# A change to a kernel

A Trainium2 kernel in raw Bass. Each change is traced through the code before it is run; then its result is given, and at the end why.

## The inputs

From the reference program:

~~~python
D_MODEL = 2048
BATCH = 1
SEQ = 256
DEPTH = 1
CHUNK = 64
ROPE_THETA = 10000.0
NORM_EPS = 1e-6
NEG_INF = -1e30
SWA_WINDOW = 128
SWA_WIN_CHUNKS = SWA_WINDOW // CHUNK
SWA_HEADS = 16
SWA_KV_HEADS = 4
SWA_HEAD_DIM = 64
SWA_WIDTH = SWA_HEADS * SWA_HEAD_DIM
MLA_HEADS = 8
MLA_Q_RANK = 512
MLA_KV_RANK = 512
MLA_NOPE_DIM = 128
MLA_ROPE_DIM = 64
MLA_V_DIM = 128
MLA_QK_DIM = MLA_NOPE_DIM + MLA_ROPE_DIM
MLA_WIDTH = MLA_HEADS * MLA_V_DIM
Q_BLOCK = 128
MIX_WIDTH = SWA_WIDTH + MLA_WIDTH
IN_SIZES = (SWA_WIDTH, SWA_KV_HEADS * SWA_HEAD_DIM, SWA_KV_HEADS * SWA_HEAD_DIM,
            MLA_Q_RANK, MLA_KV_RANK, MLA_ROPE_DIM)
IN_COLS = 1024 + 256 + 256 + 512 + 512 + 64
D_FF = 5632
MAX_OFFSET_CHUNKS = 1024
kernel_name = "hybrid_swa_sink_mla_macaron_layer"
_drawn_inputs = setup_inputs
def setup_inputs(seed: int = 0) -> dict:
    key = jax.random.key(seed)
    ks = jax.random.split(key, 32)
    f32 = jnp.float32
    def w(k, shape, fan_in):
        return jax.random.normal(k, shape, f32) * (fan_in ** -0.5)
    def gain(k, n):
        return 1.0 + 0.05 * jax.random.normal(k, (DEPTH, n), f32)
    x = jax.random.normal(ks[0], (BATCH, SEQ, D_MODEL), f32)
    offsets = jax.random.randint(ks[1], (BATCH, 1), 0, MAX_OFFSET_CHUNKS, dtype=jnp.int32) * CHUNK
    positions = (offsets + jnp.arange(SEQ, dtype=jnp.int32)[None, :]).astype(jnp.int32)
    return {
        "x": x,
        "positions": positions,
        "g_pre_ffn1": gain(ks[2], D_MODEL),
        "w_gate1": w(ks[3], (DEPTH, D_MODEL, D_FF), D_MODEL),
        "w_up1": w(ks[4], (DEPTH, D_MODEL, D_FF), D_MODEL),
        "w_down1": w(ks[5], (DEPTH, D_FF, D_MODEL), D_FF),
        "g_post_ffn1": gain(ks[6], D_MODEL),
        "g_pre_mix": gain(ks[7], D_MODEL),
        "w_in": w(ks[8], (DEPTH, D_MODEL, IN_COLS), D_MODEL),
        "attn_sinks": 0.5 * jax.random.normal(ks[9], (DEPTH, SWA_HEADS), f32),
        "g_q_a": gain(ks[10], MLA_Q_RANK),
        "w_q_b": w(ks[11], (DEPTH, MLA_Q_RANK, MLA_HEADS * MLA_QK_DIM), MLA_Q_RANK),
        "g_kv_a": gain(ks[12], MLA_KV_RANK),
        "w_kv_b": w(ks[13], (DEPTH, MLA_KV_RANK, MLA_HEADS * (MLA_NOPE_DIM + MLA_V_DIM)), MLA_KV_RANK),
        "g_out_a": gain(ks[14], SWA_WIDTH),
        "g_out_b": gain(ks[15], MLA_WIDTH),
        "w_out": w(ks[16], (DEPTH, MIX_WIDTH, D_MODEL), MIX_WIDTH),
        "g_post_mix": gain(ks[17], D_MODEL),
        "g_pre_ffn2": gain(ks[18], D_MODEL),
        "w_gate2": w(ks[19], (DEPTH, D_MODEL, D_FF), D_MODEL),
        "w_up2": w(ks[20], (DEPTH, D_MODEL, D_FF), D_MODEL),
        "w_down2": w(ks[21], (DEPTH, D_FF, D_MODEL), D_FF),
        "g_post_ffn2": gain(ks[22], D_MODEL),
        "g_final": gain(ks[23], D_MODEL),
    }
def setup_inputs(seed=0):
    import zlib
    import numpy as np
    out = dict(_drawn_inputs(seed))
    spreads = {}
    factors = {'attn_sinks': 8.0, 'g_post_ffn2': 3.582}
    for name, (base, spread) in spreads.items():
        noise = np.random.default_rng([zlib.crc32(name.encode()), seed]).standard_normal(out[name].shape)
        drawn = base * np.exp(spread * noise) if base else spread * noise
        out[name] = __import__('jax').numpy.asarray(drawn.astype(out[name].dtype))
    for name, factor in factors.items():
        out[name] = (out[name] * factor).astype(out[name].dtype)
    return out
~~~

## The kernel

This version passes the check below. Parts that the changes do not touch are left out, as marked.

~~~python
from contextlib import ExitStack
import numpy as np
import concourse.bass as bass
from concourse import mybir
F32 = mybir.dt.float32
F32R = mybir.dt.float32r
BF16 = mybir.dt.bfloat16
I32 = mybir.dt.int32
ALU = mybir.AluOpType
ACT = mybir.ActivationFunctionType
AX = mybir.AxisListType
P = 128
D = 2048
TOK = 256
NT = TOK // P
FF = 5632
CHUNK = 64
EPS = 1e-6
NEG = -1e30
COLS = 512
KT = 2
SLOTS = 4
KD = D // P
KF = FF // P
UP_UNITS = KD // KT
GU_UNITS = 2 * UP_UNITS
FCH = FF // COLS
DN_UNITS = KF // KT
DCH = D // COLS
QH, KVH, HD = 16, 4, 64
GRP = QH // KVH
MH, NOPE, ROPE_D, VD = 8, 128, 64, 128
QKD = NOPE + ROPE_D
RANK = 512
HALF = HD // 2
SWA_SCALE = HD ** -0.5
MLA_SCALE = QKD ** -0.5
COL_Q, COL_KV, COL_CQ, COL_CKV, COL_KR = 0, 1024, 1536, 2048, 2560
GAINS = [("g_pre_ffn1", 16), ("g_pre_mix", 16), ("g_pre_ffn2", 16), ("g_q_a", 4), ("g_kv_a", 4),
         ("g_out_a", 8), ("g_out_b", 8)]
GAIN_AT = {}
# ... lines 42 to 45 left out
GAIN_ROWS = _n
GAIN_1 = GAINS[0][1]
TWO_PI = 6.2831850
INV_TWO_PI_80 = 192406520023089232379658
INV_TWO_PI = [float(INV_TWO_PI_80 >> at & (1 << 12) - 1) * 2.0 ** (at - 80) for at in (66, 54, 42, 30, 18)]
MIX = {}
def _mix_chunks():
    m = 0
    names = ["q0", "q1", "kv", "kr", "cq", "ckv", "qb0", "qb1", "qb2", "kvb0", "kvb1", "kvb2", "kvb3",
             "oa0", "oa1", "oa2", "oa3", "ob0", "ob1", "ob2", "ob3"]
    for i, name in enumerate(names):
        units = 1 if name == "kr" else (RANK // P // KT if name[:2] in ("qb", "kv") and name[-1].isdigit()
                                        else 4 if name[:2] in ("oa", "ob") else UP_UNITS)
        MIX[name] = dict(first=m, units=units, last=m + units - 1, pair=2 * ((i + 1) % 2), number=i)
        m += units
    return m
MIX_UNITS = _mix_chunks()
GROUPS = [
    ("qa0", 18, 20), ("qa1", 18, 20), ("qa2", 25, 27), ("qa3", 25, 27), ("ka0", 32, 34), ("ka1", 32, 34),
    ("kr", 35, 36), ("s0", 37, 38), ("cq0", 38, 39), ("s1", 39, 40), ("o0", 39, 40), ("cq1", 40, 41),
    ("s2", 41, 42), ("o1", 41, 42), ("s3", 43, 44), ("o2", 43, 44), ("s4", 45, 46), ("o3", 45, 46),
    ("ckv0", 45, 46), ("ckv1", 46, 47), ("s5", 47, 48), ("o4", 47, 48), ("oa0", 48, 49), ("s6", 49, 50),
    ("o5", 49, 50), ("oa1", 50, 51), ("s7", 51, 52), ("o6", 51, 52), ("qn0", 52, 53), ("o7", 53, 54),
    ("oa2", 53, 54), ("qn1", 54, 55), ("oa3", 55, 56), ("qn2", 55, 56), ("qn3", 56, 57), ("kn0", 56, 57),
    ("qr0", 57, 58), ("kn1", 57, 58), ("qr1", 58, 59), ("kn2", 59, 60), ("kn3", 60, 61), ("s8", 62, 63),
    ("s9", 64, 65), ("o8", 64, 65), ("s10", 65, 66), ("s11", 66, 67), ("o9", 66, 67), ("s12", 67, 68),
    ("o10", 67, 68), ("s13", 68, 69), ("o11", 68, 69), ("o12", 69, 70), ("ob0", 69, 70), ("o13", 70, 71),
    ("ob1", 70, 71), ("ob2", 71, 72), ("ob3", 72, 73)]
CUT_GROUPS = [n for n, _, _ in GROUPS if n[:2] in ("cq", "ck", "oa", "ob")]
STEPS = [("swa", s // NT, s % NT) for s in range(KVH * NT)]
STEPS += [("mla", 0, 0), ("mla", 4, 0), ("mla", 0, 1), ("mla", 2, 1), ("mla", 4, 1), ("mla", 6, 1)]
N_SWA = KVH * NT
SCORES_AT = [35, 37, 39, 41, 43, 45, 47, 49, 60, 62, 63, 64, 65, 66]
SOFTMAX_AFTER = [m + 1 for m in SCORES_AT]
def step_shape(s):
    kind, _, t = STEPS[s]
    return (2, 2 * P) if kind == "mla" and t == 1 else (4, P)
PRE = D // P // 2
HID = COLS // P // 2
G_PRE1, G_HID1 = 0, PRE
G_PREM = G_HID1 + HID * FCH
G_MIX = G_PREM + PRE
G_PRE2 = G_MIX + len(GROUPS)
G_HID2 = G_PRE2 + PRE
GROUP = {n: G_MIX + i for i, (n, _, _) in enumerate(GROUPS)}
C_PRE1, C_HID1 = 0, PRE
C_PREM = C_HID1 + HID * FCH
C_MIX = C_PREM + PRE
C_PRE2 = C_MIX + len(CUT_GROUPS)
C_HID2 = C_PRE2 + PRE
CUT = {n: C_MIX + i for i, n in enumerate(CUT_GROUPS)}
ACT_MOVES = {"q0": 12, "q1": 19, "kv": 27, "kr": 28, "qb0": 46, "qb1": 48, "qb2": 50, "kvb0": 52,
             "kvb1": 54, "kvb2": 56, "kvb3": 58, "oa0": 62, "oa1": 66, "oa2": 70, "oa3": 74}
ACT_MOVED = {n: i + 1 for i, n in enumerate(ACT_MOVES)}
DVE_MOVES = {"cq": 36, "ckv": 43, "ob0": 78, "ob1": 82, "ob2": 86}
DVE_MOVED = {"cq": 1, "ckv": 2, "ob0": 3, "ob1": 4, "ob2": 5, "ob3": 6}
RMS = {n: i + 1 for i, n in enumerate(["h1", "y1", "hm", "cq", "ckv", "a", "b", "ym", "h2", "y2", "hf"])}
H_GROUPS_AT = {"h1": {0: (0, 1), 1: (2,), 2: (3,), 3: (4,), 4: (5,), 5: (6,), 6: (7,)},
               "hm": {0: (0, 1), 1: (2, 3), 3: (4, 5), 5: (6, 7)}}
H_MOVED_AFTER = {"h1": {j: (j,) for j in range(8)}, "hm": {2: (0, 1), 3: (2, 3), 4: (4, 5), 5: (6,), 6: (7,)}}
H_SQUARED_AFTER = {7: 0, 8: 1}
RMS_PARTS = {9: (0, 1), 10: (2,), 11: (3,)}
H_GROUPS_AT["h2"], H_MOVED_AFTER["h2"] = H_GROUPS_AT["hm"], H_MOVED_AFTER["hm"]
PRE_GAIN = {"h1": "g_pre_ffn1", "hm": "g_pre_mix", "h2": "g_pre_ffn2"}
ROPED = {"q0": 1, "q1": 2, "ka": 3, "kr": 4, "qb": 5}
# ... lines 111 to 114 left out
    plan, unit, uses, last, slot = {}, 0, [0] * SLOTS, [None] * SLOTS, 0
    for name, layer, length, times in bodies:
        slots = [(slot + j) % SLOTS for j in range(length)]
# ... lines 118 to 130 left out
def build(nc, x, positions, gains, g_post_ffn1, g_post_mix, g_post_ffn2, g_final, w_gate1, w_up1,
          w_down1, w_gate2, w_up2, w_down2, w_in, w_q_b, w_kv_b, w_out, attn_sinks, inv_freq, out):
    ctx = ExitStack()
    with ctx:
        def sb(name, shape, dt=F32):
            return ctx.enter_context(nc.sbuf_tensor(name, shape, dt))
        def overlay(region, *groups):
            made, widest = {}, 0
            for group in groups:
                with ExitStack() as scope:
                    for name, shape, dt in group:
                        made[name] = scope.enter_context(nc.sbuf_tensor(name, shape, dt))
                widest = max(widest, sum(int(np.prod(s[1:])) * (2 if d == BF16 else 4) for _, s, d in group))
            sb(region, [P, widest // 4])
            return made
        def sem(name):
            return ctx.enter_context(nc.semaphore(name))
        h = sb("h", [P, NT, D])
        w_raw = sb("w_raw", [P, SLOTS, KT * COLS])
        w_hi = sb("w_hi", [P, SLOTS, KT * COLS], F32R)
        w_lo = sb("w_lo", [P, SLOTS, KT * COLS], F32R)
        y = sb("y", [P, NT, D])
        glu = sb("glu", [P, 2, COLS])
        ident = sb("ident", [P, P])
        gain = sb("gain", [P, GAIN_ROWS])
        stat = sb("stat", [P, 108])
# ... lines 157 to 165 left out
        xT_hi, xT_lo, post_gain, v_mla, final_gain = (
            two[k] for k in ("xT_hi", "xT_lo", "post_gain", "v_mla", "final_gain"))
# ... lines 168 to 179 left out
        kaT, v_shift, kr, kr_dup, krT, q_rope, qnT, qrT = (
            one[k] for k in ("kaT", "v_shift", "kr", "kr_dup", "krT", "q_rope", "qnT", "qrT"))
# ... lines 182 to 195 left out
        bank = ctx.enter_context(nc.psum_tensor("bank", [P, 8, 512], F32))
        SSQ_Y, SSQ_H, RS_Y, RS_H = 0, 8, 10, 12
        SSQ_C, RS_C = 14, 18
        SSQ_A, RS_A, SSQ_B, RS_B = 22, 24, 26, 28
        MX, NM, DS, SUM_Y = 32, 36, 40, 44
        SUM, ESK, RD = 60, 76, 92
        raw_loaded = [sem(f"raw_loaded{s}") for s in range(SLOTS)]
        hi_ready, lo_ready, units_used = sem("hi_ready"), sem("lo_ready"), sem("units_used")
# ... lines 204 to 210 left out
        group_done, group_hi, group_moved = sem("group_done"), sem("group_hi"), sem("group_moved")
# ... lines 212 to 216 left out
        act_moved, dve_moved, latent_squared = sem("act_moved"), sem("dve_moved"), sem("latent_squared")
# ... lines 218 to 222 left out
        mix0 = plan["mix", 1]["n0"]
# ... lines 224 to 230 left out
        def group_bank(g):
            return 4 + g % 2
        def columns(w, k0, col):
            return w[k0 * P:(k0 + KT) * P, bass.ds(col, COLS)].rearrange("(k p) n -> p k n", p=P)
        def mix_source(name, u):
            if name == "kr":
                return w_in[:, COL_KR:COL_KR + ROPE_D].rearrange("(k p) n -> p k n", p=P)
            j = int(name[-1]) if name[-1].isdigit() else 0
            at = {"q0": COL_Q, "q1": COL_Q + COLS, "kv": COL_KV, "cq": COL_CQ, "ckv": COL_CKV}
            if name in at:
                return columns(w_in, KT * u, at[name])
            if name[:2] == "qb":
                return columns(w_q_b, KT * u, COLS * j)
            if name[:3] == "kvb":
                return columns(w_kv_b, KT * u, COLS * j)
            return columns(w_out, KT * u + (8 if name[:2] == "ob" else 0), COLS * j)
# ... lines 247 to 249 left out
            def load(b, j, source, c=0):
                s, back = b["slots"][j], b["back"][j]
                if back is not None:
                    sp.wait_ge(lo_ready, b["length"] * c + b["n0"] + j - back + 1)
                dst = w_raw[:, s, :].rearrange("p (k n) -> p k n", n=source.shape[2])
                sp.dma_start(dst, source).then_inc(raw_loaded[s], 16)
            def load_x(q):
                cols = slice(COLS * q, COLS * (q + 1))
                sp.dma_start(h[:, :, cols], x[:, cols].rearrange("(t p) n -> p t n", p=P)).then_inc(x_loaded[q], 16)
            def load_gain(i):
                g, n = gains[i]
                at = GAIN_AT[GAINS[i][0]]
                dst = gain_rows_1 if i == 0 else gain_rows_2[at - GAIN_1:at - GAIN_1 + n, :]
                sp.dma_start(dst, g.rearrange("(k p) -> k p", p=P)).then_inc(gains_loaded[min(i, 1)], 16)
# ... lines 264 to 267 left out
                def load_gate_up(b, col, c=0):
                    for j in range(GU_UNITS):
                        load(b, j, columns(w_gate if j < UP_UNITS else w_up, KT * (j % UP_UNITS), col), c)
                        if b["n0"] == 0 and j < 3:
                            load_x(j + 1)
                        if b["n0"] == 0 and 3 <= j < 3 + len(gains) - 1:
                            load_gain(j - 2)
# ... lines 275 to 314 left out
        def _(act):
            def cut_hi(b, j, c=0):
                s, back = b["slots"][j], b["back"][j]
                act.wait_ge(raw_loaded[s], 16 * b["per"][s] * c + 16 * (b["uses"][s] + j // SLOTS + 1))
                if back is not None:
                    act.wait_ge(units_used, b["length"] * c + b["n0"] + j - back + 1)
                nc.scalar.activation(w_hi[:, s, :], w_raw[:, s, :], ACT.Copy).then_inc(hi_ready, 1)
            def group_to_hi(g, dst, g0):
                act.wait_ge(group_done, g + 1)
                for k in range(2):
                    last = nc.scalar.activation(dst[:, k, :], bank[:, group_bank(g), TOK * k:TOK * (k + 1)],
                                                ACT.Copy, scale=gain[:, g0 + k:g0 + k + 1])
                last.then_inc(group_hi, 1)
            def h_to_xT_hi(what, g):
                group_to_hi(pre_group[what] + g, xT_hi[:, 2 * g:2 * g + 2, :], GAIN_AT[PRE_GAIN[what]] + 2 * g)
            def square_h(what, t):
                if what == "h1":
                    for q in range(4):
                        act.wait_ge(x_loaded[q], 16)
                else:
                    act.wait_ge(h_ready, h_count[what] + 4)
                last = nc.scalar.activation(y[:, t, :], h[:, t, :], ACT.Square,
                                            accum_out=stat[:, SSQ_H + t:SSQ_H + t + 1])
                if t == NT - 1:
                    last.then_inc(h_squared, 1)
            def silu(layer, c):
                act.wait_ge(units_used, GU_UNITS * c + up0[layer] + UP_UNITS)
                for t in range(NT):
                    last = nc.scalar.activation(glu[:, t, :], bank[:, t, :], ACT.Silu,
                                                scale=stat[:, RS_H + t:RS_H + t + 1])
                last.then_inc(silu_done, 1)
            def hidden_hi(layer, c):
                for g in range(HID):
                    act.wait_ge(group_done, HID * c + hid_group[layer] + g + 1)
                    src = bank[:, group_bank(hid_group[layer] + g), :].rearrange("p (k t) -> p k t", k=2)
                    nc.scalar.activation(hT_hi[:, bass.ds(4 * c + 2 * g, 2), :], src, ACT.Copy).then_inc(group_hi, 1)
            def square_y(layer, c):
                for t in range(NT):
                    if t == 0:
                        act.wait_ge(y_whole, c + DCH * (layer - 1) + 1)
                    else:
                        act.wait_ge(units_used, DN_UNITS * c + down0[layer] + DN_UNITS)
                    nc.scalar.activation(glu[:, t, :], bank[:, t, :], ACT.Square,
                                         accum_out=stat[:, bass.ds(SSQ_Y + 4 * t + c, 1)]).then_inc(y_squared, 1)
            def square_mix(i):
                act.wait_ge(dve_moved, DVE_MOVED[f"ob{i}"])
                for t in range(NT):
                    last = nc.scalar.activation(pT[:, t, :], glu[:, t, :], ACT.Square,
                                                accum_out=stat[:, SSQ_Y + 4 * t + i:SSQ_Y + 4 * t + i + 1])
                last.then_inc(y_squared, NT)
            def ffn(layer, before_it):
                b = plan["up_first", layer]
                for j in range(GU_UNITS):
# ... lines 368 to 374 left out
                    if j == 12:
                        if layer == 1:
                            act.wait_ge(gain_ready, 2)
                        act.wait_ge(rms_ready, RMS[f"h{layer}"])
                        silu(layer, 0)
                b = plan["up", layer]
# ... lines 381 to 388 left out
                for j in range(DN_UNITS):
# ... lines 390 to 392 left out
                    if j == 10 and layer == 1:
                        act.wait_ge(turns_ready, 1)
                        nc.scalar.activation(sin[:], turn[:, 6], ACT.Sin, scale=TWO_PI)
                        nc.scalar.activation(cos[:], turn[:, 7], ACT.Sin, scale=TWO_PI).then_inc(table_ready, 1)
# ... lines 397 to 402 left out
            def before_ffn1():
                act.wait_ge(gain_ready, 1)
            def before_ffn2():
                square_mix(3)
            def move(name, pieces, rs, need):
                act.wait_ge(units_used, mix0 + MIX[name]["last"] + 1)
                act.wait_ge(rms_ready, RMS[need])
                for t in range(NT):
                    for dst, col, n in pieces(t):
                        last = nc.scalar.activation(dst, bank[:, MIX[name]["pair"] + t, col:col + n], ACT.Copy,
                                                    scale=stat[:, rs + t:rs + t + 1])
                last.then_inc(act_moved, 1)
            def exps(s):
                kind, _, _ = STEPS[s]
                heads, keys = step_shape(s)
                act.wait_ge(max_ready, s + 1)
                if s >= 2:
                    act.wait_ge(group_done, GROUP[f"s{s - 2}"] + 1)
                for i in range(heads):
                    at = keys * (i // 2)
# ... lines 423 to 431 left out
            for j in range(MIX_UNITS):
                cut_hi(b, j)
                if j == 2:
                    square_y(1, DCH - 1)
                for g in H_MOVED_AFTER["hm"].get(j, ()):
                    h_to_xT_hi("hm", g)
                if j in H_SQUARED_AFTER:
                    square_h("hm", H_SQUARED_AFTER[j])
                for name, after in ACT_MOVES.items():
                    if after != j:
                        continue
                    i = int(name[-1]) if name[-1].isdigit() else 0
                    if name in ("q0", "q1"):
                        move(name, lambda t: [(q_raw[:, t, COLS * i:COLS * (i + 1)], 0, COLS)], RS_H, "hm")
                    elif name == "kv":
                        move(name, lambda t: [(kav[:, t, :], 0, COLS)], RS_H, "hm")
                    elif name == "kr":
                        move(name, lambda t: [(kr[:, t, :], 0, ROPE_D)], RS_H, "hm")
                    elif name[:2] == "qb":
                        move(name, lambda t: [(qb[:, t, COLS * i:COLS * (i + 1)], 0, COLS)], RS_C, "cq")
                    elif name[:3] == "kvb":
                        if i == 0:
                            act.wait_ge(scores_done, N_SWA)
                        move(name, lambda t: [(kn[:, t, 2 * i + e, :], 2 * P * e, P) for e in range(2)]
                             + [(v_mla[:, t, 2 * i + e, :], 2 * P * e + P, P) for e in range(2)], RS_C + 2, "ckv")
                    else:
                        if i == 0:
                            act.wait_ge(group_done, GROUP["qr1"] + 1)
                        move(name, lambda t: [(y[:, t, COLS * i:COLS * (i + 1)], 0, COLS)], RS_A, "a")
                if j in (37, 44):
                    i = int(j == 44)
                    act.wait_ge(dve_moved, i + 1)
                    for t in range(NT):
                        col = SSQ_C + 2 * i + t
# ... lines 466 to 482 left out
                if j in (54, 55):
                    t = j - 54
                    act.wait_ge(group_moved, GROUP[f"o{N_SWA - NT + t}"] + 1)
                    last = nc.scalar.activation(square_a[:, t, :], out_a[:, t, :], ACT.Square,
                                                accum_out=stat[:, SSQ_A + t:SSQ_A + t + 1])
                    if t == NT - 1:
                        last.then_inc(o_squared, 1)
                if j in (72, 73):
                    t = j - 72
                    act.wait_ge(group_moved, GROUP[f"o{len(STEPS) - 1}"] + 1)
                    act.wait_ge(scores_done, len(STEPS))
                    last = nc.scalar.activation(square_b[:, t, :], out_b[:, t, :], ACT.Square,
                                                accum_out=stat[:, SSQ_B + t:SSQ_B + t + 1])
# ... lines 496 to 502 left out
            for q in range(4):
                act.wait_ge(h_ready, h_count["hf"] + q + 1)
                for t in range(NT):
                    cols = slice(COLS * q, COLS * (q + 1))
                    last = nc.scalar.activation(y[:, t, cols], h[:, t, cols], ACT.Square,
                                                accum_out=stat[:, SSQ_Y + 4 * t + q:SSQ_Y + 4 * t + q + 1])
            last.then_inc(h_squared, 1)
            act.wait_ge(h_gained, 4)
            act.wait_ge(rms_ready, RMS["hf"])
            for q in range(4):
                cols = slice(COLS * q, COLS * (q + 1))
                nc.scalar.activation(y[:, 1, cols], gained[:, cols], ACT.Copy,
                                     scale=stat[:, RS_H + 1:RS_H + 2]).then_inc(out_ready[1], 1)
        @block.vector
        def _(dve):
            steps = [0]
            def mark(ins):
                steps[0] += 1
                ins.then_inc(dve_step, 1)
            def link(ins):
                mark(ins)
                dve.wait_ge(dve_step, steps[0])
            def cut_lo(b, j, c=0):
                s = b["slots"][j]
                dve.wait_ge(hi_ready, b["length"] * c + b["n0"] + j + 1)
                nc.vector.tensor_tensor(w_lo[:, s, :], w_raw[:, s, :], w_hi[:, s, :].bitcast(F32),
                                        ALU.subtract).then_inc(lo_ready, 1)
            def group_to_lo(g, cut, lo, hi, g0):
                dve.wait_ge(group_hi, cut + 1)
                for k in range(2):
                    last = nc.vector.scalar_tensor_tensor(
                        out=lo[:, k, :], in0=bank[:, group_bank(g), TOK * k:TOK * (k + 1)],
                        scalar=gain[:, g0 + k:g0 + k + 1], in1=hi[:, k, :].bitcast(F32),
                        op0=ALU.mult, op1=ALU.subtract)
                last.then_inc(group_moved, 1)
            def h_to_xT_lo(what, g):
                ks = slice(2 * g, 2 * g + 2)
                group_to_lo(pre_group[what] + g, pre_cut[what] + g, xT_lo[:, ks, :], xT_hi[:, ks, :],
                            GAIN_AT[PRE_GAIN[what]] + 2 * g)
            def inverse_rms(ssq, rs, n, width, factor=1.0, parts=(0, 1, 2, 3)):
                v, vh, r, t = newton[:, 0:n], newton[:, 4:4 + n], stat[:, rs:rs + n], newton[:, 8:8 + n]
                a, e = 1.0 / width / factor ** 2, EPS / factor ** 2
# ... lines 545 to 560 left out
            def rms_of_h(what, parts):
                dve.wait_ge(h_squared, h_squares[what])
                inverse_rms(SSQ_H, RS_H, NT, D, parts=parts)
            def glu_product(layer, c):
                dve.wait_ge(units_used, GU_UNITS * c + up0[layer] + GU_UNITS)
                dve.wait_ge(silu_done, c + FCH * (layer - 1) + 1)
                for t in range(NT):
                    last = nc.vector.scalar_tensor_tensor(
                        out=glu[:, t, :], in0=bank[:, 2 + t, :], scalar=stat[:, RS_H + t:RS_H + t + 1],
                        in1=glu[:, t, :], op0=ALU.mult, op1=ALU.mult)
                last.then_inc(glu_done, 1)
            def hidden_lo(layer, c):
                for g in range(HID):
                    dve.wait_ge(group_hi, HID * c + hid_cut[layer] + g + 1)
                    ks = bass.ds(4 * c + 2 * g, 2)
                    src = bank[:, group_bank(hid_group[layer] + g), :].rearrange("p (k t) -> p k t", k=2)
                    nc.vector.tensor_tensor(hT_lo[:, ks, :], src, hT_hi[:, ks, :].bitcast(F32),
                                            ALU.subtract).then_inc(group_moved, 1)
            def y_times_gain(layer, c):
                dve.wait_ge(post_loaded, 16 if layer == 1 else 48)
                cols = bass.ds(COLS * c, COLS)
                for t in range(NT):
                    dve.wait_ge(y_squared, NT * c + 2 * NT * DCH * (layer - 1) + t + 1)
                    nc.vector.tensor_tensor(y[:, t, cols], bank[:, t, :], post_gain[:, cols],
                                            ALU.mult).then_inc(y_moved, 1)
            def step_of_h(what):
                squares, factor = {"hm": (NT * DCH, 0.5), "h2": (2 * NT * DCH, 1.0), "hf": (3 * NT * DCH, 0.5)}[what]
                dve.wait_ge(y_squared, squares)
                rows = stat[:, SSQ_Y:SSQ_Y + NT * DCH].rearrange("p (t c) -> p t c", t=NT)
                link(nc.vector.tensor_reduce(stat[:, SUM_Y:SUM_Y + NT], rows, AX.X, ALU.add))
                inverse_rms(SUM_Y, RS_Y, NT, D, factor)
                dve.wait_ge(rms_ready, RMS[{"hm": "y1", "h2": "ym", "hf": "y2"}[what]])
            def update_h(q):
                cols = slice(COLS * q, COLS * (q + 1))
                for t in range(NT):
                    last = nc.vector.scalar_tensor_tensor(
                        out=h[:, t, cols], in0=y[:, t, cols], scalar=stat[:, RS_Y + t:RS_Y + t + 1],
                        in1=h[:, t, cols], op0=ALU.mult, op1=ALU.add)
                last.then_inc(h_ready, 1)
            def move_mix(i):
                dve.wait_ge(units_used, mix0 + MIX[f"ob{i}"]["last"] + 1)
                dve.wait_ge(rms_ready, RMS["b"])
                dve.wait_ge(act_moved, ACT_MOVED[f"oa{i}"])
                if i:
                    dve.wait_ge(y_squared, NT * (DCH + i))
# ... lines 606 to 616 left out
            def ffn(layer, before_it):
                b = plan["up_first", layer]
                for j in range(GU_UNITS):
# ... lines 620 to 628 left out
                    if layer == 1 and j == 10:
                        dve.wait_ge(gain_turned, 2)
                        nc.vector.tensor_copy(gain[:, GAIN_1:GAIN_ROWS],
                                              bank[:, 6, 0:GAIN_ROWS - GAIN_1]).then_inc(gain_ready, 1)
                b = plan["up", layer]
                with dve.Fori(0, FCH - 1) as c:
# ... lines 635 to 653 left out
            def before_ffn1():
                dve.wait_ge(gain_turned, 1)
                nc.vector.tensor_copy(gain[:, 0:GAIN_1], bank[:, 7, 0:GAIN_1]).then_inc(gain_ready, 1)
                dve.wait_ge(gain_ready, 1)
            def before_ffn2():
                move_mix(3)
                step_of_h("h2")
            def row_max(s):
# ... lines 662 to 670 left out
                if kind == "swa":
# ... lines 672 to 674 left out
                    nc.vector.tensor_tensor(stat[:, DS:DS + GRP], sink, mx, ALU.subtract)
                    nc.vector.tensor_scalar(stat[:, NM:NM + heads], mx, -1.0, None, ALU.mult).then_inc(max_ready, 1)
                else:
                    nc.vector.tensor_scalar(stat[:, NM:NM + heads], mx, -MLA_SCALE, None, ALU.mult).then_inc(max_ready, 1)
            def move_probabilities(s):
                kind, _, _ = STEPS[s]
                heads, _ = step_shape(s)
                dve.wait_ge(group_done, GROUP[f"s{s}"] + 1)
                if s >= 2:
                    dve.wait_ge(group_done, GROUP[f"o{s - 2}"] + 1)
                nc.vector.tensor_copy(pT[:, s % 2, :], bank[:, group_bank(GROUP[f"s{s}"]), :]).then_inc(group_moved, 1)
                total = stat[:, SUM + 4 * (s % 4):SUM + 4 * (s % 4) + heads]
                dve.wait_ge(exp_done, s + 1)
# ... lines 688 to 693 left out
            def move_output(s):
                kind, a, t = STEPS[s]
                heads, _ = step_shape(s)
                width = HD if kind == "swa" else VD
                g = GROUP[f"o{s}"]
                dve.wait_ge(group_done, g + 1)
                src = bank[:, group_bank(g), 0:heads * width].rearrange("p (i n) -> p i n", n=width)
                rd = stat[:, RD + 4 * (s % 4):RD + 4 * (s % 4) + heads].unsqueeze(2).broadcast_to([P, heads, width])
                at = (GRP * HD if kind == "swa" else VD) * a
                dst = (out_a if kind == "swa" else out_b)[:, t, at:at + heads * width]
                nc.vector.tensor_tensor(dst.rearrange("p (i n) -> p i n", n=width), src, rd, ALU.mult).then_inc(group_moved, 1)
            def move_group(name):
                g = GROUP[name]
                i = int(name[-1]) if name[-1].isdigit() else 0
                if name in CUT:
                    if name[0] == "c":
                        k0, g0, hi, lo = ((0, GAIN_AT["g_q_a"]) if name[1] == "q" else (4, GAIN_AT["g_kv_a"])) + (cT_hi, cT_lo)
                    else:
                        k0, g0, hi, lo = ((0, GAIN_AT["g_out_a"]) if name[1] == "a" else (8, GAIN_AT["g_out_b"])) + (xT_hi, xT_lo)
                    ks = slice(k0 + 2 * i, k0 + 2 * i + 2)
                    group_to_lo(g, CUT[name], lo[:, ks, :], hi[:, ks, :], g0 + 2 * i)
                    return
                dve.wait_ge(group_done, g + 1)
                if name == "kr":
                    nc.vector.tensor_copy(krT[:], bank[:, group_bank(g), 0:TOK]).then_inc(group_moved, 1)
                    return
                if name == "kn0":
                    dve.wait_ge(o_squared, 1)
                dst = {"qa": qaT, "ka": kaT, "qn": qnT, "qr": qrT, "kn": knT}[name[:2]]
                nc.vector.tensor_copy(dst[:, 2 * i:2 * i + 2, :].rearrange("p k t -> p (k t)"),
                                      bank[:, group_bank(g), :]).then_inc(group_moved, 1)
            ffn(1, before_ffn1)
            b = plan["mix", 1]
            MIX_RMS = {38: (latent_squared, 1, SSQ_C, RS_C, RANK), 46: (latent_squared, 2, SSQ_C + 2, RS_C + 2, RANK),
                       57: (o_squared, 1, SSQ_A, RS_A, QH * HD), 74: (o_squared, 2, SSQ_B, RS_B, MH * VD)}
            for j in range(MIX_UNITS):
                cut_lo(b, j)
                if j == 2:
                    step_of_h("hm")
# ... lines 733 to 742 left out
                if j in (DVE_MOVES["cq"], DVE_MOVES["ckv"]):
                    i = int(j == DVE_MOVES["ckv"])
                    name = ("cq", "ckv")[i]
                    dve.wait_ge(units_used, mix0 + MIX[name]["last"] + 1)
                    for t in range(NT):
                        last = nc.vector.tensor_scalar(latent[:, i, t, :], bank[:, MIX[name]["pair"] + t, :],
# ... lines 749 to 781 left out
            for q in range(4):
                cols = slice(COLS * q, COLS * (q + 1))
                nc.vector.scalar_tensor_tensor(out=y[:, 0, cols], in0=h[:, 0, cols], scalar=stat[:, RS_H:RS_H + 1],
                                               in1=final_gain[:, cols], op0=ALU.mult, op1=ALU.mult).then_inc(out_ready[0], 1)
        @block.gpsimd
        def _(pool):
            steps = [0]
            def link(ins):
                steps[0] += 1
                ins.then_inc(pool_step, 1)
                pool.wait_ge(pool_step, steps[0])
            link(nc.gpsimd.memset(ident[:], 0.0))
            nc.gpsimd.affine_select(out=ident[:], in_=ident[:], compare_op=ALU.not_equal, fill=1.0, base=0,
                                    pattern=[[-1, P]], channel_multiplier=1).then_inc(ident_ready, 1)
            pool.wait_ge(rope_loaded, 32)
            pool.wait_ge(h_squared, 1)
            link(nc.gpsimd.tensor_copy(pos_f[:], pos_i[:]))
            angle, high, low, product, near, total = (turn[:, i] for i in range(6))
# ... lines 800 to 804 left out
            link(nc.gpsimd.tensor_tensor(low, angle, high, ALU.subtract))
            def wrap(value, unit):
                link(nc.gpsimd.tensor_scalar(near, value, 1.5 * 2.0 ** 23 * unit, None, ALU.add))
                link(nc.gpsimd.tensor_scalar(near, near, 1.5 * 2.0 ** 23 * unit, None, ALU.subtract))
                link(nc.gpsimd.tensor_tensor(value, value, near, ALU.subtract))
# ... lines 810 to 820 left out
            nc.gpsimd.tensor_copy(turn[:, 7], total).then_inc(turns_ready, 1)
            pool.wait_ge(units_used, mix0)
            link(nc.gpsimd.memset(early[:], 0.0))
            link(nc.gpsimd.memset(early[:, 0:CHUNK], 1.0))
# ... lines 825 to 828 left out
            def rotate(src, dst, t, heads):
                c = cos[:, t, :].unsqueeze(1).broadcast_to([P, heads, HALF])
                s = sin[:, t, :].unsqueeze(1).broadcast_to([P, heads, HALF])
                x1, x2, tmp = src[:, :, 0:HALF], src[:, :, HALF:HD], rope_tmp[:, 0:heads, :]
                nc.gpsimd.tensor_tensor(dst[:, :, 0:HALF], x1, c, ALU.mult)
                link(nc.gpsimd.tensor_tensor(tmp, x2, s, ALU.mult))
                link(nc.gpsimd.tensor_tensor(dst[:, :, 0:HALF], dst[:, :, 0:HALF], tmp, ALU.subtract))
                nc.gpsimd.tensor_tensor(dst[:, :, HALF:HD], x2, c, ALU.mult)
                link(nc.gpsimd.tensor_tensor(tmp, x1, s, ALU.mult))
                return nc.gpsimd.tensor_tensor(dst[:, :, HALF:HD], dst[:, :, HALF:HD], tmp, ALU.add)
            heads_of = lambda a, n: a.rearrange("p (h n) -> p h n", n=n)
            pool.wait_ge(table_ready, 1)
            for i in range(2):
                pool.wait_ge(act_moved, ACT_MOVED[f"q{i}"])
                for t in range(NT):
                    cols = slice(COLS * i, COLS * (i + 1))
                    last = rotate(heads_of(q_raw[:, t, cols], HD), heads_of(q_rot[:, t, cols], HD), t, 8)
                    if t < NT - 1:
                        link(last)
                last.then_inc(roped, 1)
                pool.wait_ge(roped, ROPED[f"q{i}"])
            pool.wait_ge(act_moved, ACT_MOVED["kv"])
            for t in range(NT):
                link(rotate(heads_of(kav[:, t, 0:KVH * HD], HD), ka_dup[:, t, :, 0, :], t, KVH))
                last = nc.gpsimd.tensor_copy(ka_dup[:, t, :, 1, :], ka_dup[:, t, :, 0, :])
            last.then_inc(roped, 1)
            pool.wait_ge(act_moved, ACT_MOVED["kr"])
            for t in range(NT):
                link(rotate(kr[:, t:t + 1, :], kr_dup[:, t, 0:1, :], t, 1))
                last = nc.gpsimd.tensor_copy(kr_dup[:, t, 1, :], kr_dup[:, t, 0, :])
            last.then_inc(roped, 1)
            pool.wait_ge(act_moved, ACT_MOVED["qb2"])
            for t in range(NT):
                src = heads_of(qb[:, t, :], QKD)[:, :, NOPE:QKD]
                last = rotate(src, q_rope[:, t, :, :], t, MH)
                if t < NT - 1:
                    link(last)
            last.then_inc(roped, 1)
            pool.wait_ge(final_loaded, 16)
            for q in range(4):
                pool.wait_ge(h_ready, h_count["hf"] + q + 1)
                cols = slice(COLS * q, COLS * (q + 1))
                nc.gpsimd.tensor_tensor(gained[:, cols], h[:, 1, cols], final_gain[:, cols],
                                        ALU.mult).then_inc(h_gained, 1)
        @block.tensor
        def _(pe):
            def unit(b, j, hi, lo, k0, first, last_one, pair=0, c=0, width=COLS, whole=None, free=None):
                s = b["slots"][j]
                pe.wait_ge(lo_ready, b["length"] * c + b["n0"] + j + 1)
                tiles = KT * COLS // width
                for t in range(NT):
                    if free:
                        pe.wait_ge(free[0], free[1] + t)
                    for k in range(tiles):
                        tok = slice(t * P, (t + 1) * P)
                        a_hi, a_lo = hi[:, k0 + k, tok], lo[:, k0 + k, tok]
                        b_hi, b_lo = (w[:, s, k * width:(k + 1) * width] for w in (w_hi, w_lo))
                        acc = bank[:, pair + t, 0:width]
                        nc.tensor.matmul(acc, a_hi, b_hi, start=first and k == 0, stop=False)
                        nc.tensor.matmul(acc, a_hi, b_lo, start=False, stop=False)
                        last = nc.tensor.matmul(acc, a_lo, b_hi, start=False, stop=last_one and k == tiles - 1)
                    if last_one and whole is not None and t == 0:
                        last.then_inc(whole, 1)
                last.then_inc(units_used, 1)
            def transposes(g, source, c=0, per=0, blocks=4):
                if per or g >= 2:
                    pe.wait_ge(group_moved, per * c + g - 1)
                for n in range(blocks):
                    last = nc.tensor.transpose(bank[:, group_bank(g), P * n:P * (n + 1)], source(n // 2, n % 2), ident[:])
                last.then_inc(group_done, 1)
            def h_group(what, g):
                if what == "h1":
                    pe.wait_ge(x_loaded[g // 2], 16)
                else:
                    pe.wait_ge(h_ready, h_count[what] + g // 2 + 1)
                transposes(pre_group[what] + g, lambda i, t: h[:, t, P * (2 * g + i):P * (2 * g + i + 1)])
            def hidden_groups(layer, c):
                pe.wait_ge(glu_done, c + FCH * (layer - 1) + 1)
                for g in range(HID):
                    transposes(hid_group[layer] + g, lambda i, t: glu[:, t, P * (2 * g + i):P * (2 * g + i + 1)],
                               c=c, per=HID)
            def before_unit(what, j):
                for g in H_GROUPS_AT[what].get(j, ()):
                    h_group(what, g)
                if j < PRE:
                    pe.wait_ge(group_moved, pre_group[what] + j + 1)
            def ffn(layer):
                b = plan["up_first", layer]
                for j in range(GU_UNITS):
                    before_unit(f"h{layer}", j)
                    if layer == 1 and j == 9:
                        n = GAIN_ROWS - GAIN_1
                        pe.wait_ge(gains_loaded[1], 16 * (len(gains) - 1))
                        nc.tensor.transpose(bank[:, 6, 0:n], gain_rows_2, ident[0:n, 0:n]).then_inc(gain_turned, 1)
                    k = j % UP_UNITS
                    unit(b, j, xT_hi, xT_lo, KT * k, k == 0, k == UP_UNITS - 1, pair=2 * (j // UP_UNITS))
# ... lines 925 to 934 left out
                for j in range(DN_UNITS):
                    if j == 3:
                        hidden_groups(layer, FCH - 1)
                    if j == DN_UNITS - 2:
                        pe.wait_ge(group_moved, hid_group[layer] + HID * FCH)
                    unit(b, j, hT_hi, hT_lo, KT * j, j == 0, j == DN_UNITS - 1, whole=y_whole)
                b = plan["down", layer]
# ... lines 942 to 973 left out
            def values(s):
                kind, a, t = STEPS[s]
                heads, keys = step_shape(s)
                g = GROUP[f"o{s}"]
                pe.wait_ge(group_moved, max(g - 1, GROUP[f"s{s}"] + 1))
                for i in range(heads):
                    if kind == "swa":
# ... lines 981 to 990 left out
                    else:
                        for k in range(keys // P):
                            n = P * (i * keys // P + k)
                            last = nc.tensor.matmul(bank[:, group_bank(g), VD * i:VD * (i + 1)], pT[:, s % 2, n:n + P],
                                                    v_mla[:, k, a + i, :], start=k == 0, stop=k == keys // P - 1)
                last.then_inc(group_done, 1)
            def mix_group(name):
                i = int(name[-1]) if name[-1].isdigit() else 0
                g = GROUP[name]
                kind = name.rstrip("0123456789")
                if kind == "qa":
                    pe.wait_ge(roped, ROPED["q0" if i < 2 else "q1"])
                    transposes(g, lambda k, t: q_rot[:, t, P * (2 * i + k):P * (2 * i + k + 1)])
                elif kind == "ka":
                    pe.wait_ge(roped, ROPED["ka"])
                    transposes(g, lambda k, t: ka_dup[:, t, 2 * i + k, :, :].rearrange("p e n -> p (e n)"))
                elif kind == "kr":
                    pe.wait_ge(roped, ROPED["kr"])
                    transposes(g, lambda k, t: kr_dup[:, t, :, :].rearrange("p e n -> p (e n)"), blocks=2)
                elif kind in ("cq", "ckv"):
                    pe.wait_ge(dve_moved, DVE_MOVED[kind])
                    transposes(g, lambda k, t: latent[:, int(kind == "ckv"), t, P * (2 * i + k):P * (2 * i + k + 1)])
                elif kind == "oa":
                    pe.wait_ge(group_moved, GROUP[f"o{2 * i + 1}"] + 1)
                    transposes(g, lambda k, t: out_a[:, t, P * (2 * i + k):P * (2 * i + k + 1)])
                elif kind == "ob":
                    pe.wait_ge(group_moved, GROUP[f"o{N_SWA + 2 + i}"] + 1)
                    transposes(g, lambda k, t: out_b[:, t, P * (2 * i + k):P * (2 * i + k + 1)])
                elif kind == "qn":
                    pe.wait_ge(act_moved, ACT_MOVED["qb2"])
                    transposes(g, lambda k, t: qb[:, t, QKD * (2 * i + k):QKD * (2 * i + k) + NOPE])
                elif kind == "qr":
                    pe.wait_ge(roped, ROPED["qb"])
                    transposes(g, lambda k, t: q_rope[:, t, 4 * i + 2 * k:4 * i + 2 * k + 2, :].rearrange("p h n -> p (h n)"))
                elif kind == "kn":
                    pe.wait_ge(act_moved, ACT_MOVED[f"kvb{i}"])
                    transposes(g, lambda k, t: kn[:, t, 2 * i + k, :])
                elif kind == "s":
# ... lines 1029 to 1033 left out
            def mixer():
# ... lines 1035 to 1038 left out
                for name, chunk in MIX.items():
                    for u in range(chunk["units"]):
# ... lines 1041 to 1045 left out
                        for s, at in enumerate(SCORES_AT):
                            if at == m:
                                if s == 0:
                                    pe.wait_ge(masks_ready, 1)
                                    pe.wait_ge(group_moved, GROUP["ka1"] + 1)
                                if s == 1:
                                    pe.wait_ge(v_shifted, 32)
                                if s >= N_SWA:
                                    pe.wait_ge(group_moved, GROUP["kn1" if s == N_SWA else "kn3"] + 1)
                                scores(s)
                        if u == 0 and chunk["number"] >= 2:
                            pe.wait_ge(*moved[names[chunk["number"] - 2]])
                        if name[:2] == "qb":
                            if u == 0:
                                pe.wait_ge(group_moved, GROUP["cq1"] + 1)
                            hi, lo, k0 = cT_hi, cT_lo, KT * u
                        elif name[:3] == "kvb":
                            if u == 0:
                                pe.wait_ge(group_moved, GROUP["ckv1"] + 1)
                            hi, lo, k0 = cT_hi, cT_lo, 4 + KT * u
                        elif name[:2] in ("oa", "ob"):
                            if name[-1] == "0":
                                pe.wait_ge(group_moved, GROUP[f"{name[:2]}{u}"] + 1)
                            hi, lo, k0 = xT_hi, xT_lo, KT * u + (8 if name[:2] == "ob" else 0)
                        else:
                            hi, lo, k0 = xT_hi, xT_lo, KT * u
                        unit(b, m, hi, lo, k0, u == 0, u == chunk["units"] - 1, pair=chunk["pair"],
                             width=ROPE_D if name == "kr" else COLS)
            pe.wait_ge(ident_ready, 1)
            pe.wait_ge(gains_loaded[0], 16)
            nc.tensor.transpose(bank[:, 7, 0:GAIN_1], gain_rows_1, ident[0:GAIN_1, 0:GAIN_1]).then_inc(gain_turned, 1)
            ffn(1)
            mixer()
            ffn(2)
_INS = ["x", "positions", "g_pre_ffn1", "w_gate1", "w_up1", "w_down1", "g_post_ffn1", "g_pre_mix", "w_in",
        "attn_sinks", "g_q_a", "w_q_b", "g_kv_a", "w_kv_b", "g_out_a", "g_out_b", "w_out", "g_post_mix",
        "g_pre_ffn2", "w_gate2", "w_up2", "w_down2", "g_post_ffn2", "g_final"]
def kernel(**inputs):
    import concourse.bacc as bacc
    from concourse.bass_utils import run_bass_kernel_spmd
    nc = bacc.Bacc("TRN2", target_bir_lowering=False, num_devices=1)
    arrays, ap = {}, {}
    for name in _INS:
# ... lines 1089 to 1091 left out
        ap[name] = nc.dram_tensor(f"in_{name}", a.shape, mybir.dt.from_np(a.dtype), kind="ExternalInput").ap()
    freq = np.power(10000.0, -np.arange(HALF) / HALF).astype(np.float32)
    arrays["inv_freq"] = freq
    inv_freq = nc.dram_tensor("inv_freq", freq.shape, F32, kind="ExternalInput").ap()
    out = nc.dram_tensor("out", (TOK, D), F32, kind="ExternalOutput").ap()
# ... lines 1097 to 1102 left out
~~~

## The check

Each version is built for the chip and then run in the instruction-level simulator with its race detector on. The run must end, and the outputs must be finite and agree with the reference within bounds. A version can fail by a data race, a semaphore race, a deadlock, NaN or inf, wrong values, a read of memory that it has not written, or a refusal by the build. The simulator fills memory that was never written with NaN and refuses most reads of bytes that still belong to an earlier tile. The race detector takes semaphore waits and drains, with what follows from them, as order. Queue order serves between TensorE's matmuls and transposes, except in the row-tile case below; on another engine it does not order a compute instruction's write after an earlier compute instruction's read, whatever the distance. It also counts as data races, when nothing orders them, two engines on one PSUM bank and 32-partition quadrant, reads included; two matmuls from different row tiles of one tiling mode into one bank and quadrant; and two Pool instructions in which different Q7 cores both read or both write the same 16 partitions, the cores being counted from each operand's start partition. A wait on an engine's compute instruction covers its earlier compute instructions. Most reads of SBUF or PSUM bytes last written under another tensor's name are refused, padding included.

## Change 1, to the kernel above

~~~diff
--- before.py
+++ after.py
@@ -62,6 +62,7 @@
 MIX_UNITS = _mix_chunks()
 GROUPS = [
     ("qa0", 18, 20), ("qa1", 18, 20), ("qa2", 25, 27), ("qa3", 25, 27), ("ka0", 32, 34), ("ka1", 32, 34),
+    ("kx", 31, 33),
     ("kr", 35, 36), ("s0", 37, 38), ("cq0", 38, 39), ("s1", 39, 40), ("o0", 39, 40), ("cq1", 40, 41),
     ("s2", 41, 42), ("o1", 41, 42), ("s3", 43, 44), ("o2", 43, 44), ("s4", 45, 46), ("o3", 45, 46),
     ("ckv0", 45, 46), ("ckv1", 46, 47), ("s5", 47, 48), ("o4", 47, 48), ("oa0", 48, 49), ("s6", 49, 50),
@@ -446,7 +447,9 @@
                     elif name == "kv":
                         move(name, lambda t: [(kav[:, t, :], 0, COLS)], RS_H, "hm")
                     elif name == "kr":
-                        move(name, lambda t: [(kr[:, t, :], 0, ROPE_D)], RS_H, "hm")
+                        act.wait_ge(units_used, mix0 + MIX[name]["last"] + 1)
+                        nc.scalar.activation(krT[0:ROPE_D, :], bank[0:ROPE_D, MIX[name]["pair"], 0:TOK],
+                                             ACT.Copy).then_inc(act_moved, 1)
                     elif name[:2] == "qb":
                         move(name, lambda t: [(qb[:, t, COLS * i:COLS * (i + 1)], 0, COLS)], RS_C, "cq")
                     elif name[:3] == "kvb":
@@ -714,6 +717,12 @@
                     group_to_lo(g, CUT[name], lo[:, ks, :], hi[:, ks, :], g0 + 2 * i)
                     return
                 dve.wait_ge(group_done, g + 1)
+                if name == "kx":
+                    for t in range(NT):
+                        last = nc.vector.tensor_scalar(kr[:, t, :], bank[:, group_bank(g), ROPE_D * t:ROPE_D * (t + 1)],
+                                                       stat[:, RS_H + t:RS_H + t + 1], None, ALU.mult)
+                    last.then_inc(group_moved, 1)
+                    return
                 if name == "kr":
                     nc.vector.tensor_copy(krT[:], bank[:, group_bank(g), 0:TOK]).then_inc(group_moved, 1)
                     return
@@ -852,7 +861,7 @@
                 link(rotate(heads_of(kav[:, t, 0:KVH * HD], HD), ka_dup[:, t, :, 0, :], t, KVH))
                 last = nc.gpsimd.tensor_copy(ka_dup[:, t, :, 1, :], ka_dup[:, t, :, 0, :])
             last.then_inc(roped, 1)
-            pool.wait_ge(act_moved, ACT_MOVED["kr"])
+            pool.wait_ge(group_moved, GROUP["kx"] + 1)
             for t in range(NT):
                 link(rotate(kr[:, t:t + 1, :], kr_dup[:, t, 0:1, :], t, 1))
                 last = nc.gpsimd.tensor_copy(kr_dup[:, t, 1, :], kr_dup[:, t, 0, :])
@@ -872,23 +881,32 @@
                                         ALU.mult).then_inc(h_gained, 1)
         @block.tensor
         def _(pe):
-            def unit(b, j, hi, lo, k0, first, last_one, pair=0, c=0, width=COLS, whole=None, free=None):
+            def unit(b, j, hi, lo, k0, first, last_one, pair=0, c=0, whole=None, free=None):
                 s = b["slots"][j]
                 pe.wait_ge(lo_ready, b["length"] * c + b["n0"] + j + 1)
-                tiles = KT * COLS // width
                 for t in range(NT):
                     if free:
                         pe.wait_ge(free[0], free[1] + t)
-                    for k in range(tiles):
+                    for k in range(KT):
                         tok = slice(t * P, (t + 1) * P)
                         a_hi, a_lo = hi[:, k0 + k, tok], lo[:, k0 + k, tok]
-                        b_hi, b_lo = (w[:, s, k * width:(k + 1) * width] for w in (w_hi, w_lo))
-                        acc = bank[:, pair + t, 0:width]
+                        b_hi, b_lo = (w[:, s, k * COLS:(k + 1) * COLS] for w in (w_hi, w_lo))
+                        acc = bank[:, pair + t, :]
                         nc.tensor.matmul(acc, a_hi, b_hi, start=first and k == 0, stop=False)
                         nc.tensor.matmul(acc, a_hi, b_lo, start=False, stop=False)
-                        last = nc.tensor.matmul(acc, a_lo, b_hi, start=False, stop=last_one and k == tiles - 1)
+                        last = nc.tensor.matmul(acc, a_lo, b_hi, start=False, stop=last_one and k == KT - 1)
                     if last_one and whole is not None and t == 0:
                         last.then_inc(whole, 1)
+                last.then_inc(units_used, 1)
+            def rope_key(b, m, pair):
+                s = b["slots"][m]
+                pe.wait_ge(lo_ready, b["n0"] + m + 1)
+                acc = bank[0:ROPE_D, pair, 0:TOK]
+                for k in range(KD):
+                    b_hi, b_lo = (w[:, s, k * ROPE_D:(k + 1) * ROPE_D] for w in (w_hi, w_lo))
+                    nc.tensor.matmul(acc, b_hi, xT_hi[:, k, :], start=k == 0, stop=False)
+                    nc.tensor.matmul(acc, b_hi, xT_lo[:, k, :], start=False, stop=False)
+                    last = nc.tensor.matmul(acc, b_lo, xT_hi[:, k, :], start=False, stop=k == KD - 1)
                 last.then_inc(units_used, 1)
             def transposes(g, source, c=0, per=0, blocks=4):
                 if per or g >= 2:
@@ -1004,6 +1022,13 @@
                 elif kind == "ka":
                     pe.wait_ge(roped, ROPED["ka"])
                     transposes(g, lambda k, t: ka_dup[:, t, 2 * i + k, :, :].rearrange("p e n -> p (e n)"))
+                elif kind == "kx":
+                    pe.wait_ge(act_moved, ACT_MOVED["kr"])
+                    pe.wait_ge(group_moved, g - 1)
+                    for t in range(NT):
+                        last = nc.tensor.transpose(bank[:, group_bank(g), ROPE_D * t:ROPE_D * (t + 1)],
+                                                   krT[0:ROPE_D, t * P:(t + 1) * P], ident[0:ROPE_D, 0:ROPE_D])
+                    last.then_inc(group_done, 1)
                 elif kind == "kr":
                     pe.wait_ge(roped, ROPED["kr"])
                     transposes(g, lambda k, t: kr_dup[:, t, :, :].rearrange("p e n -> p (e n)"), blocks=2)
@@ -1069,8 +1094,10 @@
                             hi, lo, k0 = xT_hi, xT_lo, KT * u + (8 if name[:2] == "ob" else 0)
                         else:
                             hi, lo, k0 = xT_hi, xT_lo, KT * u
-                        unit(b, m, hi, lo, k0, u == 0, u == chunk["units"] - 1, pair=chunk["pair"],
-                             width=ROPE_D if name == "kr" else COLS)
+                        if name == "kr":
+                            rope_key(b, m, chunk["pair"])
+                        else:
+                            unit(b, m, hi, lo, k0, u == 0, u == chunk["units"] - 1, pair=chunk["pair"])
             pe.wait_ge(ident_ready, 1)
             pe.wait_ge(gains_loaded[0], 16)
             nc.tensor.transpose(bank[:, 7, 0:GAIN_1], gain_rows_1, ident[0:GAIN_1, 0:GAIN_1]).then_inc(gain_turned, 1)
~~~

### Trace

1. The diff, hunk by hunk.
- `GROUPS` gains `("kx", 31, 33)` after `ka1` and before `kr`. Every later `GROUP[...]`, `G_PRE2` and `G_HID2` rises by 1, and the bank parity of the later groups flips.
- ACT's `kr` move now copies `bank[0:64, pair, 0:256]` to `krT[0:64, :]` and increments `act_moved`.
- DVE's `move_group` gains `kx`: two `tensor_scalar` from the group bank into `kr[:, t, :]`, then `group_moved`.
- Pool waits on `group_moved` for `kx` instead of `act_moved` for `kr`.
- PE's `unit` loses `width`; the new `rope_key` writes `bank[0:64, pair, 0:256]`.
- PE's `mix_group` gains `kx`: it waits on `act_moved` and `group_moved`, does two transposes, and increments `group_done`.
- `mixer` calls `rope_key` for chunk `kr`.

2. Unit numbers first. `_mix_chunks` gives q0 0-7, q1 8-15, kv 16-23 (no trailing digit, so 8 units), kr 24, cq 25-32, ckv 33-40. The `kr` pair is `2 * ((3 + 1) % 2)` = 0. `MIX["kr"]["last"]` is 24.

3. Does `rope_key` read its weights correctly? The `kr` load has source shape [128, 16, 64], which fills 16*64 = 1024 = `KT * COLS` elements of a slot. Trip k=0 reads columns 0:64, k=7 reads 448:512, k=15 reads 960:1024. The stationary operand is [128, 64] and the moving one is [128, 256], so the output is 64 partitions by 256 columns, 1 KiB of one bank. The product is w.T @ xT, the rope key transposed, with hi·hi, hi·lo and lo·hi terms. `start` holds only at k=0. The values match what `unit` formed, transposed.

4. Is bank 0 free at unit 24 and safe afterwards? Its previous user is q1 (number 1, pair 0). Chunk number 3 at u == 0 waits `moved[names[1]]`. Its next user is ckv (number 5, pair 0), which waits `moved[names[3]]`, still the `kr` increment of `act_moved`. In between, cq writes pair 2. The ACT copy waits `units_used >= mix0 + 25`, which `rope_key`'s last matmul meets. PE and ACT do not meet on bank 0.

5. Is the lost RMS scale restored, and lost waits harmless? ACT dropped `rms_ready` and the per-token scale, since tokens now lie on the free dimension. In `kx` the token is the partition again, and DVE multiplies by `stat[:, RS_H + t]`. The q0, q1 and kv moves on ACT already waited for `RMS["hm"]` before their `act_moved` increments, and `kx` follows `act_moved` through PE and `group_done`. So the scalar is complete when DVE reads it.

6. Are the operands of the `kx` transposes legal in shape? The input is `krT[0:64, 128t:128t+128]` with identity [64, 64]; the output is 128 partitions by 64 columns, at 0:64 and 64:128 of the group bank. Both have base row 0, so no different row tiles arise. DVE reads the same columns. The dtype of `krT` stands in an omitted declaration, so that stays open. ACT writes `krT` under that name before PE reads it; the later DVE overwrite for group `kr` waits `group_done` for `kr`, issued later on PE, so it follows the `kx` read.

7. Now the place of `kx` in the order. Indices from `GROUPS`: qa0..qa3 are G_MIX+0..3, ka0 is G_MIX+4, ka1 is G_MIX+5, kx is G_MIX+6, kr is G_MIX+7. The first number of each tuple is the PE unit and the second the DVE unit: 18, 18, 25, 25, 32, 32, then 31 for `kx`, then 35. Before the change both columns never fell along the list. Now `kx` has the higher index but the earlier times, 31 < 32 and 33 < 34. Does any wait rely on list order matching issue order?

8. PE at unit 31 enters `kx`. `pe.wait_ge(act_moved, ACT_MOVED["kr"])` needs 4: q0, q1, kv, kr. ACT does the `kr` move at j = 28, after unit 24 of PE, so this passes.
Next, `pe.wait_ge(group_moved, g - 1)` needs G_MIX+5. The groups with indices below G_MIX supply G_MIX; qa0..qa3, moved by DVE at units 20 and 27, bring it to G_MIX+4. The fifth increment must come from another mix group. The only candidates before `kr` are ka0, ka1 and kx itself.

9. Can ka0 be moved while PE stands there? DVE's `move_group("ka0")` does `dve.wait_ge(group_done, g + 1)` with G_MIX+5. `group_done` holds G_MIX+4 after qa3. Its fifth increment would be `kx`'s own last transpose, and ka0's follows at unit 32, both behind the wait at unit 31. One queue's instruction behind a blocked wait cannot run.
DVE at unit 33 would take `kx` first and wait for `group_done >= G_MIX+7`, which also needs ka0 and ka1. Even that point is not needed: PE at unit 31 never proceeds. The wait graph is PE on `group_moved`, DVE on `group_done`, each fed only by the other.

10. Does any other increment reach `group_moved`? The printed increments are in `group_to_lo`, `hidden_lo`, `move_probabilities`, `move_output` and `move_group`, one per group. The later ones all belong to `kx` itself, behind its own wait, or to groups PE issues after unit 31. So the count stays at G_MIX+4.

11. The dispatch loop inside `mixer` is left out. The printed tuples and the matching printed test `if at == m` for `SCORES_AT` show dispatch by unit. Dispatchers that walked the list strictly in order on both PE and DVE would put `kx` behind ka1 and avoid the cycle; those lines cannot be settled here.

12. Remaining places. Pool waits `group_moved >= GROUP["kx"] + 1`, after ka is roped; ka0 and ka1 need only `ROPED["ka"]`, so this adds no second cycle. Bank parity changes together in writer and reader through `group_bank`, and `per=HID`=2 keeps it constant across hidden loop trips. Later waits use `GROUP` names and shift along.

13. Forecast: the arithmetic, banks and scale hold up. The fault met first is the wait for G_MIX+5 at unit 31, which needs a group that PE issues at unit 32. It is met on every schedule if groups are dispatched by their unit number, so the run should stall in the mixer. The doubts are the omitted dispatch line and the dtype of `krT`.

Verdict before the run: it deadlocks (chance of passing: 8 in 100).

### Result

The version deadlocked.

~~~text
DeadlockException: Deadlock detected!
simulate(): machine quiescent with 58 timeline(s) still parked — deadlock:
  core 0 I-1603: parked on SemWait { wait: SyncWait { sync_type: semaphore, id: 106, ant_name: Some("units_used"), wait_mode: sem_ge_imm, wait_value: Some(296), wait_reg: None }, receive_overhead_ns: 8 }
  core 0 I-3007: parked on SemWait { wait: SyncWait { sync_type: semaphore, id: 124, ant_name: Some("group_done"), wait_mode: sem_ge_imm, wait_value: Some(45), wait_reg: None }, receive_overhead_ns: 7 }
  core 0 I-4360: parked on SemWait { wait: SyncWait { sync_type: semaphore, id: 126, ant_name: Some("group_moved"), wait_mode: sem_ge_imm, wait_value: Some(45), wait_reg: None }, receive_overhead_ns: 35 }
[cut]
~~~

## Trying a fix

Steps 7 to 9 found it. G_MIX is 38, so DVE's `group_done` 45 and the 45 on `group_moved` (Pool's wait) both ask for `kx` at index 44, issued before ka0 and ka1. `units_used` 296 is 264 + 32: unit 31 never finished. The message is cut. `kx` needs the index before ka0.

~~~diff
--- before.py
+++ after.py
@@ -62,6 +62,6 @@
 MIX_UNITS = _mix_chunks()
 GROUPS = [
-    ("qa0", 18, 20), ("qa1", 18, 20), ("qa2", 25, 27), ("qa3", 25, 27), ("ka0", 32, 34), ("ka1", 32, 34),
-    ("kx", 31, 33),
+    ("qa0", 18, 20), ("qa1", 18, 20), ("qa2", 25, 27), ("qa3", 25, 27), ("kx", 31, 33),
+    ("ka0", 32, 34), ("ka1", 32, 34),
     ("kr", 35, 36), ("s0", 37, 38), ("cq0", 38, 39), ("s1", 39, 40), ("o0", 39, 40), ("cq1", 40, 41),
     ("s2", 41, 42), ("o1", 41, 42), ("s3", 43, 44), ("o2", 43, 44), ("s4", 45, 46), ("o3", 45, 46),
~~~

With `kx` at 42, PE waits for `group_moved` 41 and DVE for `group_done` 43, both reachable at units 31 and 33. ka1 at unit 32 now needs `kx` moved; DVE reaches unit 33 without unit 32 of PE, since that slot needs only unit 29. Both columns rise along the list again. The remaining risk is the left-out declaration of `krT`: its dtype, or the region shared with other names, which ACT now writes earlier. Chance of passing: 80 in 100.

The patched version passed the check.

The run confirms that the stall is gone with `kx` at 42, and the left-out `krT` declaration raised no fault; the patched version was not run on a chip. It cures the fault. The message names no engine, so giving the two waits to DVE and Pool was inference; PE's own wait, for `group_moved` 43, is not in the part shown. Dispatch by unit is a guess at left-out lines. ka1 at unit 32 now waits for DVE's `kx`. Raising the numbers of `kx` to 34 and 35 instead is another place, untested.

## Why change 1 failed

`group_done` and `group_moved` are cumulative, so a group's index must match its turn on both engines. The rule comes from the code: `g - 1` on PE counts the moves of all groups up to index `g - 2`, and `g + 1` on DVE counts the finished groups up to `g` itself. Before the change neither number column fell along `GROUPS`, which protected these waits. A chip would hang too (not run): unsatisfiable waits are a cause of kernel hangs listed on the Trainium skill's page "Debugging Trainium Hangs".

The trace in hindsight. The forecast was right, by the true cause; steps 7 to 9 decided it.

Steps 7 and 11 took dispatch by unit number from the tuples, since the loop in `mixer` is left out; the parked values agree with that. Step 4 rested on `moved`, whose definition is also left out, and step 6 left the dtype of `krT` open. The patched version keeps the same `krT` transposes, `rope_key` and RMS scaling, so those doubts close for this check. No second fault showed.

To carry over. When a group is inserted into a list whose index sets cumulative semaphore thresholds, check that its position agrees with its issue order on both the producing and the draining engine. Here the sign to look for is a number column that falls along `GROUPS`: a threshold can then count a group whose turn comes later.
